# A change to a kernel

A Trainium2 kernel in raw Bass. Each change is traced through the code before it is run; then its result is given, and at the end why.

## The inputs

From the reference program:

~~~python
D_MODEL = 1024
BATCH = 1
SEQ = 512
DEPTH = 2
GRID_W = 64
CTX_LEN = 256
BLOCK_Q = 128
CHUNK = 128
ROPE_BASE = 10000.0
EPS = 1e-6
A_HEADS = 6
A_KV_HEADS = 2
A_GROUP = A_HEADS // A_KV_HEADS
A_HEAD_DIM = 64
A_WIDTH = A_HEADS * A_HEAD_DIM
B_GROUPS = 4
B_GROUP_DIM = 64
B_WIDTH = B_GROUPS * B_GROUP_DIM
C_HEADS = 4
C_QK_DIM = 48
C_V_DIM = 2 * C_QK_DIM
C_WIDTH = C_HEADS * C_V_DIM
MIX_WIDTH = A_WIDTH + B_WIDTH + C_WIDTH
IN_SIZES = (A_WIDTH, A_KV_HEADS * A_HEAD_DIM, A_KV_HEADS * A_HEAD_DIM,
            B_WIDTH, B_WIDTH,
            2 * C_HEADS * C_QK_DIM, 2 * C_HEADS * C_QK_DIM, C_WIDTH)
IN_WIDTH = 2304
D_FF = 2816
N_MOD = 9
kernel_name = "hymba_style_gqa_gmlp_diffattn_macaron_dit"
_drawn_inputs = setup_inputs
def setup_inputs(seed: int = 0) -> dict:
    key = jax.random.key(seed)
    ks = jax.random.split(key, 24)
    f32 = jnp.float32
    nrm = lambda k, shape, s: jax.random.normal(k, shape, f32) * s
    gain = lambda k, shape: 1.0 + 0.05 * jax.random.normal(k, shape, f32)
    return {
        "x": nrm(ks[0], (BATCH, SEQ, D_MODEL), 1.0),
        "c": nrm(ks[1], (BATCH, D_MODEL), 1.0),
        "ctx": nrm(ks[2], (BATCH, CTX_LEN, D_MODEL), 1.0),
        "c_ctx": nrm(ks[3], (D_MODEL,), 1.0),
        "w_mod": nrm(ks[4], (DEPTH, D_MODEL, N_MOD * D_MODEL), 0.5 * D_MODEL ** -0.5),
        "b_mod": nrm(ks[5], (DEPTH, N_MOD * D_MODEL), 0.02),
        "g_ffn1": gain(ks[6], (DEPTH, D_MODEL)),
        "w_ffn1_in": nrm(ks[7], (DEPTH, D_MODEL, 2 * D_FF), D_MODEL ** -0.5),
        "w_ffn1_out": nrm(ks[8], (DEPTH, D_FF, D_MODEL), D_FF ** -0.5),
        "g_mix": gain(ks[9], (DEPTH, D_MODEL)),
        "w_mix_in": nrm(ks[10], (DEPTH, D_MODEL, IN_WIDTH), D_MODEL ** -0.5),
        "w_mix_out": nrm(ks[11], (DEPTH, MIX_WIDTH, D_MODEL), MIX_WIDTH ** -0.5),
        "g_qnorm": gain(ks[12], (DEPTH, A_HEAD_DIM)),
        "g_knorm": gain(ks[13], (DEPTH, A_HEAD_DIM)),
        "g_vnorm": gain(ks[14], (DEPTH, B_WIDTH)),
        "w_spatial": nrm(ks[15], (DEPTH, B_GROUPS, CHUNK, CHUNK), CHUNK ** -0.5),
        "b_spatial": gain(ks[16], (DEPTH, B_GROUPS, CHUNK)),
        "lambda_vecs": nrm(ks[17], (DEPTH, 4, C_QK_DIM), 0.1),
        "g_subln": gain(ks[18], (DEPTH, C_V_DIM)),
        "g_ffn2": gain(ks[19], (DEPTH, D_MODEL)),
        "w_ffn2_in": nrm(ks[20], (DEPTH, D_MODEL, 2 * D_FF), D_MODEL ** -0.5),
        "w_ffn2_out": nrm(ks[21], (DEPTH, D_FF, D_MODEL), D_FF ** -0.5),
        "g_final": gain(ks[22], (D_MODEL,)),
    }
def setup_inputs(seed=0):
    import zlib
    import numpy as np
    out = dict(_drawn_inputs(seed))
    spreads = {}
    factors = {'g_ffn1': 5.155,
     'g_mix': 3.651,
     'g_qnorm': 8.0,
     'g_knorm': 8.0,
     'g_vnorm': 7.899,
     'b_spatial': 7.575,
     'g_subln': 21.244,
     'g_ffn2': 5.705}
    for name, (base, spread) in spreads.items():
        noise = np.random.default_rng([zlib.crc32(name.encode()), seed]).standard_normal(out[name].shape)
        drawn = base * np.exp(spread * noise) if base else spread * noise
        out[name] = __import__('jax').numpy.asarray(drawn.astype(out[name].dtype))
    for name, factor in factors.items():
        out[name] = (out[name] * factor).astype(out[name].dtype)
    return out
~~~

## The kernel

This version passes the check below. Parts that the changes do not touch are left out, as marked.

~~~python
from contextlib import ExitStack
import math
import numpy as np
import concourse.bass as bass
from concourse import mybir
F32 = mybir.dt.float32
F32R = mybir.dt.float32r
ALU = mybir.AluOpType
ACT = mybir.ActivationFunctionType
AX = mybir.AxisListType
ds = bass.ds
P = 128
D = 1024
KD = D // P
NLAT, NCTX = 512, 256
T = NLAT + NCTX
TT = T // P
TLAT = NLAT // P
DEPTH = 2
# ... lines 20 to 24 left out
HA, KVA, DA = 6, 2, 64
HC, DC, DV = 4, 48, 96
SLOT = 2048
IN_W = 2304
COLS = {"qa": 0, "ka": 384, "va": 512, "u": 640, "v": 896, "qc": 1152, "kc": 1536, "vc": 1920}
MIX_UNITS = ("v", "u", "va_vc", "vc", "qa", "qa_ka", "c0", "c1", "c2")
MIX_PIECES = {
# ... lines 32 to 36 left out
NMU = len(MIX_UNITS)
SC_A = DA ** -0.5
SC_C = DC ** -0.5
FFN_UNITS = sum(GROUPS) + 4 * len(GROUPS)
def mix_tiles(unit, last):
    return TLAT if last and unit in ("v", "u", "qa", "c0") else TT
# ... lines 43 to 49 left out
    last = l == DEPTH - 1
# ... lines 51 to 68 left out
        self.units, self.groups = [], []
# ... lines 70 to 75 left out
        self.n, self.ng, self.na = len(self.units), len(self.groups), HA * 2 * len(groups)
        self.nga = HA * len(groups)
# ... lines 78 to 87 left out
        for job in self.first_preps:
# ... lines 89 to 95 left out
    def job(self, i):
        return i if i < self.na else 2 * i - self.na
# ... lines 98 to 102 left out
        nk, k0 = self.keys(i)
# ... lines 104 to 121 left out
    last = l == DEPTH - 1
# ... lines 123 to 131 left out
        att = Attention(last)
# ... lines 133 to 138 left out
PHASES = plan_phases()
AT = []
# ... lines 141 to 148 left out
    units, tiles = 1, 0
    for kind, l, which in PHASES:
# ... lines 151 to 170 left out
    col, end = 256 * unit, 256 * unit + 256
# ... lines 172 to 182 left out
def build(nc, A, out):
    with ExitStack() as ctx:
        base = (nc.sbuf_base + 31) // 32 * 32
        top = nc.sbuf_usable_end
        def at(name, shape, dt, offset):
            n = 4
            for s in shape[1:]:
                n *= s
            assert base + offset + n <= top, (name, offset + n, top - base)
            return nc.alloc_sbuf_tensor_at(name, shape, dt, offset=base + offset)
        o = 0
        X = at("X", [P, KD, T], F32, o); o += 4 * KD * T
        XN_AT = o; o += 8 * KD * T
        R_AT = o; o += 16 * SLOT
        ST_AT = o; o += 8 * SLOT
        M_AT = o
        XN = at("XN", [P, 2, KD, T], F32R, XN_AT)
        XLOAD = at("XLOAD", [P, TT, D], F32, XN_AT)
        R = at("R", [P, 2, 2, SLOT], F32R, R_AT)
        ST = at("ST", [P, 2, SLOT], F32, ST_AT)
# ... lines 203 to 213 left out
        QA = at("QA", [P, TT, 512], F32, M_AT)
        QC = at("QC", [P, TT, 16, 64], F32, M_AT + 12288)
# ... lines 216 to 230 left out
        K1 = at("K1", [P, 2, T], F32R, R_AT + 24576)
        Q0 = at("Q0", [P, 2, T], F32R, M_AT + 73728)
# ... lines 233 to 238 stand in the diff
        OUTB = at("OUTB", [P, 4, D], F32, XN_AT)
        OJ = at("OJ", [P, 2, D], F32, XN_AT + 16384)
        GF = at("GF", [P, D], F32, XN_AT + 24576)
        o = M_AT + 73728 + 8 * T
        def const(name, shape, dt=F32):
            nonlocal o
            t = at(name, shape, dt, o)
            n = 4
            for s in shape[1:]:
                n *= s
            o += (n + 31) // 32 * 32
            return t
        IDENT = const("IDENT", [P, P])
        ONE = const("ONE", [P, 1])
        NEGH = const("NEGH", [P, 48])
        VEC = const("VEC", [P, 80])
        BM = const("BM", [P, 18 * KD])
        SCV = const("SCV", [P, KD, 2])
        MODS = const("MODS", [P, 18 * KD, 2])
        AA = const("AA", [P, KD, 2])
        GG = const("GG", [P, KD, 2])
        ROPA = const("ROPA", [P, 2, TLAT, DA])
        ROPC = const("ROPC", [P, 2, TLAT, DC])
        GQK = const("GQK", [P, 2, DA])
        GV = const("GV", [P, 256])
        GS = const("GS", [P, 1])
        RST = const("RST", [P, 8])
        MSQ = const("MSQ", [P, 8])
        MSS = const("MSS", [P, 8])
        SM = const("SM", [P, 64])
# ... lines 269 to 273 left out
        VSS = const("VSS", [P, 8])
# ... lines 275 to 279 left out
        FSS = const("FSS", [P, TLAT])
        FMS = const("FMS", [P, TLAT])
        FRS = const("FRS", [P, TLAT])
        PS = ctx.enter_context(nc.psum_tensor("PS", [P, 8, 512], F32))
        PF = PS[:, :, :].rearrange("p b n -> p (b n)")
        sems = {}
        def sem(name):
            s = ctx.enter_context(nc.semaphore(name))
            sems[name] = s
            return s
        w_landed = [sem("w_landed0"), sem("w_landed1")]
        w_hi, w_split, unit_done, evacuated = sem("w_hi"), sem("w_split"), sem("unit_done"), sem("evacuated")
        mw_landed = [sem("mw_landed0"), sem("mw_landed1")]
        ms_landed = [sem(f"ms_landed{i}") for i in range(3)]
        mr_done, mr_t = sem("mr_done"), sem("mr_t")
        ms_used, mac_done, acc_clear, fin_mm, mod_ready = (sem("ms_used"), sem("mac_done"), sem("acc_clear"),
                                                           sem("fin_mm"), sem("mod_ready"))
        gate_ready = sem("gate_ready")
        silu_done, h_hi, h_lo = sem("silu_done"), sem("h_hi"), sem("h_lo")
        sqa_done = sem("sqa_done")
        sq_done, ss_done, st_mm, ms_done, rstd_done = (sem("sq_done"), sem("ss_done"), sem("st_mm"),
                                                       sem("ms_done"), sem("rstd_done"))
        bc_mm, nt_done, ny_done, xn_hi, xn_lo, ab_done = (sem("bc_mm"), sem("nt_done"), sem("ny_done"),
                                                          sem("xn_hi"), sem("xn_lo"), sem("ab_done"))
        cst, vrow_in, vec_t, vec_ev, scv_done = (sem("cst"), sem("vrow_in"), sem("vec_t"), sem("vec_ev"),
                                                 sem("scv_done"))
        x_in, xt_mm, xt_ev, rope_in, layer_in = (sem("x_in"), sem("xt_mm"), sem("xt_ev"), sem("rope_in"),
                                                 sem("layer_in"))
        mix_mm, mix_act, mix_lo = sem("mix_mm"), sem("mix_act"), sem("mix_lo")
        ws_t, ws_hi, ws_lo = sem("ws_t"), sem("ws_hi"), sem("ws_lo")
        v_sq, v_ms, v_rstd, v_n, v_hi, v_lo = (sem("v_sq"), sem("v_ms"), sem("v_rstd"), sem("v_n"), sem("v_hi"),
                                               sem("v_lo"))
# ... lines 312 to 316 left out
        s_mm, mx_done, ex_done, p_done, t_mm, t_hi, t_lo = (sem("s_mm"), sem("mx_done"), sem("ex_done"),
                                                            sem("p_done"), sem("t_mm"), sem("t_hi"), sem("t_lo"))
        pv_mm, y_hi, y_lo = sem("pv_mm"), sem("y_hi"), sem("y_lo")
# ... lines 320 to 333 left out
        BC = PF[:, 3072:3072 + T]
# ... lines 335 to 356 left out
            part, h, tiles, _ = att.groups[g]
            return part, h, slice(tiles[0] * P, (tiles[-1] + 1) * P), 6 + g % 2 if part == "A" else 6
# ... lines 359 to 364 stand in the diff
        def parts(p, l, which):
            u, e, h, m, n = AT[p].get("units", 0), AT[p].get("evac", 0), 0, 0, 0
            out_ = []
            slots = module_slots(l, which)
            for g, size in enumerate(GROUPS):
# ... lines 370 to 374 left out
        def count(p, key):
            return AT[p].get(key, 0)
# ... lines 377 to 383 left out
        def next_is_prefetched(p, u):
            nxt = u + 1
            if nxt >= TOTAL["units"]:
                return False
            return not any(ph[0] == "out" and AT[i]["units"] == nxt for i, ph in enumerate(PHASES))
# ... lines 389 to 394 left out
        def _(sp):
# ... lines 396 to 425 left out
            for p, (kind, l, which) in enumerate(PHASES):
# ... lines 427 to 468 left out
                if kind == "mix":
                    u0 = count(p, "units")
                    for w, name in enumerate(MIX_UNITS):
                        u = u0 + w
                        slot_free(u)
                        if len(MIX_PIECES[name]) == 1:
                            c0, n = MIX_PIECES[name][0]
# ... lines 476 to 482 left out
                        if w == 1:
                            products_done(sp, u0 - 1)
                            sp.dma_start(GQK[:, 0, :], A["g_qnorm"][l].partition_broadcast(P)).then_inc(layer_in, 16)
                            sp.dma_start(GQK[:, 1, :], A["g_knorm"][l].partition_broadcast(P)).then_inc(layer_in, 16)
                            sp.dma_start(GV[:, :], A["g_vnorm"][l].partition_broadcast(P)).then_inc(layer_in, 16)
                            sp.dma_start(WSR[:, :, :], A["w_spatial"][l].rearrange("g p q -> p g q")) \
                                .then_inc(layer_in, 16)
# ... lines 490 to 500 stand in the diff
                            sp.dma_start(dst[b * 64:(b + 1) * 64, 0:3, :], src).then_inc(w_landed[u % 2], 16)
                        src = w_mo[l, 384:640, cols].rearrange("(j r) c -> r j c", r=P)
                        sp.dma_start(dst[:, 3:5, :], src).then_inc(w_landed[u % 2], 16)
                        src = w_mo[l, 640:1024, cols].rearrange("(j r) c -> r j c", r=DV)
                        sp.dma_start(dst[0:DV, 5:9, :], src).then_inc(w_landed[u % 2], 16)
            products_done(sp, TOTAL["units"] - 1)
            sp.dma_start(GF[:, :], A["g_final"].partition_broadcast(P)).then_inc(gf_in, 16)
            for t in range(TLAT):
                sp.wait_ge(f_n, t + 1)
# ... lines 510 to 512 left out
        def _(pool):
# ... lines 514 to 520 left out
            for p, (kind, l, which) in enumerate(PHASES):
                if kind == "norm":
# ... lines 523 to 540 left out
                    nt = tok // P
                    pool.tensor_tensor(RST[:, 0:nt], MSQ[:, 0:nt], NEGH[:, 0:nt], ALU.pow).then_inc(rstd_done, 1)
                if kind == "mix":
                    last = l == DEPTH - 1
# ... lines 545 to 562 left out
        def dve_mix(dve, p, l, last, link, split_lo):
            u0, n0, lo0 = count(p, "units"), count(p, "mix_mm"), count(p, "mix_lo")
            ntq = TLAT if last else TT
            tok = NLAT if last else T
            n = lo = 0
            for w, name in enumerate(MIX_UNITS):
                if w + 1 < NMU:
                    split_lo(u0 + w + 1)
                tiles = mix_tiles(name, last)
                if name == "v":
                    dve.wait_ge(layer_in, 80 * (l + 1))
                    link(dve.tensor_tensor(LVP[:, :, :], LV[:, 0:4:2, :], LV[:, 1:4:2, :], ALU.mult))
                    dve.tensor_reduce(LM[:, 0:2], LVP[:, :, :], AX.X, ALU.add).then_inc(lam_v, 1)
                    dve.wait_ge(ws_hi, l + 1)
                    dve.tensor_tensor(WST[:, 1, :, :], PS[:, 6, :].rearrange("p (g q) -> p g q", g=4),
                                      WST[:, 0, :, :].bitcast(F32), ALU.subtract).then_inc(ws_lo, 1)
                if name == "u":
                    dve.wait_ge(v_sq, count(p, "v_tiles") + ntq)
                    dve.tensor_scalar(VMS[:, 0:ntq], VSS[:, 0:ntq], 1.0 / 256, EPS, ALU.mult, ALU.add) \
# ... lines 582 to 654 left out
            sb, tb, hb, gb, cb = (count(p, k) for k in ("score", "tile", "half", "group", "yc"))
            def prep_lo(job):
                dst = prep_dst(job)
                for n, t0, m in prep_tiles(att, job):
                    dve.wait_ge(t_hi, hb + n + 1)
                    tok_ = slice(t0 * P, (t0 + m) * P)
                    for b in range(2):
                        rows = slice(64 * b, 64 * b + 64)
                        src = half_bank(n, m)[rows]
# ... lines 664 to 667 left out
                        else:
                            for half in ((rows,) if job[0] == "C" else (slice(0, 64), slice(64, 128))):
                                ins = dve.tensor_tensor(dst[b][half, 1, tok_], src,
                                                        dst[b][rows, 0, tok_].bitcast(F32), ALU.subtract)
                    ins.then_inc(t_lo, 1)
            def maxima(i, c):
                nk, k0 = att.keys(i)
                scale = SC_A if i < att.na else SC_C
                b, j = att.score_buf(i, c), att.col(i, c)
                dve.wait_ge(s_mm, sb + att.job(i) + c + 1)
                link(dve.tensor_reduce(SM[:, 12 + j:13 + j], PF[:, b * 1024:b * 1024 + nk], AX.X, ALU.max))
                dve.tensor_scalar(SM[:, j:j + 1], SM[:, 12 + j:13 + j], -scale, None, ALU.mult).then_inc(mx_done, 1)
            def weights(i):
                nk, k0 = att.keys(i)
                nc_, pb, j = att.comps(i), att.prob_buf(i, 0), att.col(i, 0)
                dve.wait_ge(ex_done, sb + att.job(i) + nc_)
                link(dve.reciprocal(SM[:, 8 + j:8 + j + nc_], SM[:, 4 + j:4 + j + nc_]))
                if nc_ == 1:
                    dve.tensor_scalar(PB[:, pb, 0:nk], PB[:, pb, 0:nk], SM[:, 8 + j:9 + j], None, ALU.mult) \
                        .then_inc(p_done, 1)
                else:
                    link(dve.tensor_scalar(PB[:, 3, 0:nk], PB[:, 3, 0:nk], SM[:, 9 + j:10 + j], LM[:, 5:6],
                                           ALU.mult, ALU.mult))
                    dve.scalar_tensor_tensor(PB[:, pb, 0:nk], PB[:, pb, 0:nk], SM[:, 8 + j:9 + j],
                                             PB[:, 3, 0:nk], ALU.mult, ALU.subtract).then_inc(p_done, 1)
            for job in att.first_preps:
                prep_lo(job)
            for i in att.steps:
                if 0 <= i + 1 < att.n:
                    weights(i + 1)
                if 0 <= i + 3 < att.n:
                    maxima(i + 3, 0)
                g = att.ends(i, 4)
                if g is not None and g < att.nga:
                    part, h, toks, bank = y_places(att, g)
                    rows = slice(64 * (h // 3), 64 * (h // 3) + 64)
                    dve.wait_ge(y_hi, gb + g + 1)
                    dve.tensor_tensor(Y[rows, 1, h % 3, toks], PS[rows, bank, 0:2 * P],
                                      Y[rows, 0, h % 3, toks].bitcast(F32), ALU.subtract).then_inc(y_lo, 1)
                g = att.ends(i, 4)
                if g is not None and g >= att.nga:
                    dve.wait_ge(yst_mm, cb + g - att.nga + 1)
# ... lines 710 to 718 left out
                if g is not None and g >= att.nga:
                    part, h, toks, bank = y_places(att, g)
                    dve.wait_ge(y_hi, gb + g + 1)
                    dve.tensor_tensor(Y[0:DV, 1, 3 + h, toks], YSQ[0:DV, g % 2, :],
                                      Y[0:DV, 0, 3 + h, toks].bitcast(F32), ALU.subtract).then_inc(y_lo, 1)
                if 0 <= i < att.n:
                    g = att.units[i][2]
                    q0 = (att.units[i][3] % 2) * P
                    for n, a, m in att.parts(i):
                        dve.wait_ge(t_hi, hb + n + 1)
                        dve.tensor_tensor(PT[:, g % 2, 1, a:a + m, q0:q0 + P],
                                          half_bank(n, m).rearrange("p (k q) -> p k q", q=P),
                                          PT[:, g % 2, 0, a:a + m, q0:q0 + P].bitcast(F32), ALU.subtract) \
                            .then_inc(t_lo, 1)
                if att.na <= i + 3 < att.n:
# ... lines 734 to 739 stand in the diff
            b = ROT[:, 1, 0:heads * d].rearrange("p (h d) -> p h d", d=d)
            dve.tensor_tensor(a, x, cos.unsqueeze(1).broadcast_to([P, heads, d]), ALU.mult)
# ... lines 742 to 749 left out
        def pe_mix(pe, p, l, last, passes):
            u0, n0, lo0 = count(p, "units"), count(p, "mix_mm"), count(p, "mix_lo")
# ... lines 752 to 811 left out
            sb, tb, hb, gb, cb = (count(p, k) for k in ("score", "tile", "half", "group", "yc"))
# ... lines 813 to 827 left out
            def scores(i):
                part, h, g, t = att.units[i]
                nk, k0 = att.keys(i)
                if i == 0 or att.units[i - 1][:2] != (part, h):
                    pe.wait_ge(t_lo, hb + att.needs(i))
                for c in range(att.comps(i)):
                    b, n = att.score_buf(i, c), att.job(i) + c
                    if n >= 2:
                        pe.wait_ge(ex_done, sb + n - 1)
                    if part == "A":
                        q, k = prep_dst(("A", "q", h // 2))[h % 2], (K0, K1)[h // 3]
                    else:
                        q, k = c_q(h)[c], c_k(h)[c]
                    q = q[:, t * P:(t + 1) * P]
                    second = h % 2 if part == "A" else c
                    hi = slice(64 * second, 64 * second + 64)
                    for j0 in range(0, nk, 512):
                        jn = min(512, nk - j0)
                        dst = PF[:, b * 1024 + j0:b * 1024 + j0 + jn]
                        pe.matmul(dst, q[hi], k[hi, 1, k0 + j0:k0 + j0 + jn], start=True, stop=False)
                        ins = pe.matmul(dst, q, k[:, 0, k0 + j0:k0 + j0 + jn], start=False, stop=True)
                    ins.then_inc(s_mm, 1)
            def transposes(i, b):
                pe.wait_ge(p_done, tb + i + 1)
                nk, k0 = att.keys(i)
# ... lines 853 to 859 left out
            def values(g):
                part, h, tiles, final = att.groups[g]
                nk, k0 = att.keys(final)
# ... lines 863 to 868 left out
                rows = P if part == "A" else DV
# ... lines 870 to 879 left out
            for i in att.steps:
                if att.na <= i + 3 < att.n:
                    scores(i + 3)
                g, early = att.ends(i, 1), ("C", "q", 1) in att.preps.get(i, [])
                if g is not None and early:
                    values(g)
                for job in att.preps.get(i, []):
                    prep(job)
                if 0 <= i + 1 < att.n:
                    transposes(i + 1, 0)
                if i + 4 < att.na:
                    scores(i + 4)
                if 0 <= i + 1 < att.n:
                    transposes(i + 1, 1)
                if g is not None and not early:
                    values(g)
                g = att.ends(i, 3)
                if g is not None and g >= att.nga:
                    pe.wait_ge(yr_done, cb + g - att.nga + 1)
                    if g == att.nga:
                        pe.wait_ge(y_lo, gb + g)
                    else:
                        pe.wait_ge(yn_done, cb + g - att.nga)
# ... lines 903 to 915 left out
        def _(act):
            def split_hi(u, it=None):
# ... lines 918 to 925 stand in the diff
                ins = act.activation(SCV[:, :, i], VEC[:, i * KD:(i + 1) * KD], ACT.Silu)
            ins.then_inc(scv_done, 1)
            for p, (kind, l, which) in enumerate(PHASES):
                last = l == DEPTH - 1
                if kind == "norm":
# ... lines 931 to 944 left out
                    for k in range(KD):
# ... lines 946 to 948 left out
                        ins = act.activation(NY[:, k % 2, 0:NLAT], NT[:, k % 2, 0:NLAT], ACT.Identity,
                                             scale=AA[:, k, 0:1], bias=MODS[:, shift + k, 0:1])
                        if both:
                            ins = act.activation(NY[:, k % 2, NLAT:T], NT[:, k % 2, NLAT:T], ACT.Identity,
                                                 scale=AA[:, k, 1:2], bias=MODS[:, shift + k, 1:2])
# ... lines 954 to 975 left out
                if kind == "mix":
                    u0, n0 = count(p, "units"), count(p, "mix_mm")
                    n = 0
                    for w, name in enumerate(MIX_UNITS):
                        if w + 1 < NMU:
                            split_hi(u0 + w + 1)
                        if name == "va_vc":
                            act.wait_ge(v_n, l + 1)
                            nt = TLAT if last else TT
                            act.activation(VN[:, 0, 0:nt, :], VF[:, 0:nt, :], ACT.Copy).then_inc(v_hi, 1)
                        for t in range(mix_tiles(name, last)):
# ... lines 987 to 992 left out
                            elif name == "va_vc":
                                act.activation(VA[:, 0, t, :], b[:, 0:128], ACT.Copy)
                                act.activation(VC[:, 0, t, 0:128], b[:, 128:256], ACT.Copy).then_inc(mix_act, 1)
                            elif name == "vc":
                                act.activation(VC[:, 0, t, 128:384], b, ACT.Copy).then_inc(mix_act, 1)
                            elif name == "qa":
                                act.activation(QA[:, t, 0:256], b, ACT.Copy).then_inc(mix_act, 1)
                            elif name == "qa_ka":
                                act.activation(QA[:, t, 256:512], b, ACT.Copy).then_inc(mix_act, 1)
                            else:
                                for c0, h0, hn, j0, jn in c_pieces(int(name[1])):
                                    ins = act.activation(
                                        QC[:, t, h0:h0 + 2 * hn - 1:2, j0:j0 + jn],
                                        b[:, c0:c0 + hn * jn].rearrange("p (h j) -> p h j", j=jn), ACT.Copy)
                                ins.then_inc(mix_act, 1)
                            if name == "v":
                                act.wait_ge(mix_act, n0 + n + 1)
                                act.activation(VJ[:, t, :], VF[:, t, :], ACT.Square,
                                               accum_out=VSS[:, t:t + 1]).then_inc(v_sq, 1)
                            n += 1
                        if name == "v":
                            act.wait_ge(ws_t, l + 1)
                            act.activation(WST[:, 0, :, :], PS[:, 6, :].rearrange("p (g q) -> p g q", g=4),
                                           ACT.Copy).then_inc(ws_hi, 1)
# ... lines 1017 to 1024 left out
                    sb, tb, hb, gb, cb = (count(p, k) for k in ("score", "tile", "half", "group", "yc"))
                    def prep_hi(job):
                        dst = prep_dst(job)
                        for n, t0, m in prep_tiles(att, job):
                            act.wait_ge(t_mm, hb + n + 1)
                            tok_ = slice(t0 * P, (t0 + m) * P)
                            for b in range(2):
                                rows = slice(64 * b, 64 * b + 64)
                                src = half_bank(n, m)[rows]
# ... lines 1034 to 1039 left out
                    def exps(i, c):
                        nk, k0 = att.keys(i)
                        b, pb, j = att.score_buf(i, c), att.prob_buf(i, c), att.col(i, c)
                        act.wait_ge(mx_done, sb + att.job(i) + c + 1)
                        if c and i > att.na:
                            act.wait_ge(p_done, tb + i)
                        act.activation(PB[:, pb, 0:nk], PF[:, b * 1024:b * 1024 + nk], ACT.Exp,
                                       scale=SC_A if i < att.na else SC_C, bias=SM[:, j:j + 1],
                                       accum_out=SM[:, 4 + j:5 + j]).then_inc(ex_done, 1)
                    for job in att.first_preps:
                        prep_hi(job)
                    for i in att.steps:
                        if 0 <= i + 2 < att.n:
                            exps(i + 2, 0)
                        g = att.ends(i, 3)
                        if g is not None:
                            part, h, toks, bank = y_places(att, g)
                            act.wait_ge(pv_mm, gb + g + 1)
                            if part == "A":
                                rows = slice(64 * (h // 3), 64 * (h // 3) + 64)
# ... lines 1060 to 1067 left out
                        if 0 <= i < att.n:
# ... lines 1069 to 1072 left out
                            for n, a, m in att.parts(i):
                                act.wait_ge(t_mm, hb + n + 1)
                                act.activation(PT[:, g % 2, 0, a:a + m, q0:q0 + P],
                                               half_bank(n, m).rearrange("p (k q) -> p k q", q=P),
                                               ACT.Copy).then_inc(t_hi, 1)
                        if att.na <= i + 2 < att.n:
# ... lines 1079 to 1084 stand in the diff
                            act.wait_ge(yn_done, cb + g - att.nga + 1)
                            act.activation(Y[0:DV, 0, 3 + h, toks], YSQ[0:DV, g % 2, :], ACT.Copy) \
# ... lines 1087 to 1094 stand in the diff
                act.wait_ge(f_t, t + 1)
                if t >= 2:
                    act.wait_ge(f_sq, t - 1)
                act.activation(OJ[:, t % 2, :], PF[:, 1024 * (t % 2):1024 * (t % 2) + D], ACT.Square,
                               accum_out=FSS[:, t:t + 1]).then_inc(f_sq, 1)
        @block.vector
        def _(dve):
            steps = [0]
            def link(ins):
                steps[0] += 1
                ins.then_inc(dve_step, 1)
# ... lines 1106 to 1114 stand in the diff
                dve.wait_ge(mac_done, piece + 1 if it is None else piece + 1 + 2 * it)
                for v in range(2):
                    col = SCV[:, k, v:v + 1] if it is None else SCV[:, ds(2 * it + k, 1), v:v + 1]
                    ins = dve.scalar_tensor_tensor(ACC[:, v, :], MW[:, slot, :], col, ACC[:, v, :], ALU.mult, ALU.add)
# ... lines 1119 to 1122 left out
            def finish_module(q, n, place=FN):
                dve.wait_ge(fin_mm, n + 1)
                dve.tensor_tensor(MODS[:, q * KD:(q + 1) * KD, :], place.rearrange("p (k v) -> p k v", v=2),
                                  BM[:, q * KD:(q + 1) * KD].unsqueeze(2).broadcast_to([P, KD, 2]), ALU.add) \
                    .then_inc(mod_ready, 1)
                dve.wait_ge(mod_ready, n + 2)
            dve.wait_ge(vec_t, 1)
            dve.tensor_copy(VEC[:, :], PS[:, 0, 0:80]).then_inc(h_lo, 1)
            dve.tensor_copy(BM[:, 0:72], PS[:, 1, 0:72]).then_inc(mac_done, 1)
            dve.tensor_copy(BM[:, 72:144], PS[:, 1, 128:200]).then_inc(vec_ev, 1)
            dve.wait_ge(vec_ev, 1)
            for k in range(KD):
                dve.wait_ge(xt_mm, k + 1)
                b = 2048 if k % 2 else 1024
                dve.tensor_copy(X[:, k, :], PF[:, b:b + T]).then_inc(xt_ev, 1)
# ... lines 1138 to 1147 left out
            for p, (kind, l, which) in enumerate(PHASES):
                last = l == DEPTH - 1
                if kind == "norm":
                    both = has_ctx("norm", l, which)
                    tok = T if both else NLAT
                    nt = tok // P
                    sc = (NMOD * l + 3 * which + 1) * KD
                    gcol = 16 + 16 * which + KD * l
                    dve.scalar_tensor_tensor(AA[:, :, :], MODS[:, sc:sc + KD, :], 1.0,
                                             VEC[:, gcol:gcol + KD].unsqueeze(2).broadcast_to([P, KD, 2]),
                                             ALU.add, ALU.mult).then_inc(ab_done, 1)
                    dve.wait_ge(st_mm, count(p, "stat") + 1)
                    link(dve.tensor_reduce(MSS[:, 0:nt], MS7.rearrange("p (a t) -> p t a", t=8)[:, 0:nt, :], AX.X,
                                           ALU.add))
                    dve.tensor_scalar(MSQ[:, 0:nt], MSS[:, 0:nt], 1.0 / D, EPS, ALU.mult, ALU.add).then_inc(ms_done, 1)
                    dve.wait_ge(bc_mm, count(p, "stat") + 1)
                    def scaled(k):
                        if k >= 2:
                            dve.wait_ge(ny_done, count(p, "ny") + k - 1)
                        dve.tensor_tensor(NT[:, k % 2, 0:tok], X[:, k, 0:tok], BC[:, 0:tok], ALU.mult) \
                            .then_inc(nt_done, 1)
# ... lines 1169 to 1180 left out
                if kind == "ffn":
# ... lines 1182 to 1185 left out
                    for g, part, u0, e0, h0, n, q in parts(p, l, which):
# ... lines 1187 to 1219 left out
                        for i in range(n):
# ... lines 1221 to 1228 left out
                            for b, lat, cx in ((0, a_lat, a_ctx), (1, b_lat, b_ctx)):
# ... lines 1230 to 1232 left out
                                if both:
                                    ins = dve.scalar_tensor_tensor(X[:, m, NLAT:T], cx, GG[:, m, 1:2],
                                                                   X[:, m, NLAT:T], ALU.mult, ALU.add)
                            ins.then_inc(evacuated, 1)
                if kind == "mix":
# ... lines 1238 to 1248 stand in the diff
                        ins = dve.scalar_tensor_tensor(X[:, m, 0:NLAT], a_lat, MODS[:, gate + m, 0:1],
                                                       X[:, m, 0:NLAT], ALU.mult, ALU.add)
                        if not last:
                            ins = dve.scalar_tensor_tensor(X[:, m, NLAT:T], a_ctx, MODS[:, gate + m, 1:2],
# ... lines 1253 to 1255 left out
            dve.tensor_scalar(FMS[:, :], FSS[:, :], 1.0 / D, EPS, ALU.mult, ALU.add).then_inc(f_ms, 1)
# ... lines 1257 to 1263 left out
        def _(pe):
# ... lines 1265 to 1330 left out
            for p, (kind, l, which) in enumerate(PHASES):
                last = l == DEPTH - 1
                if kind == "norm":
                    nt = (T if has_ctx("norm", l, which) else NLAT) // P
                    pe.wait_ge(mod_ready, count(p, "fin") + (norm_module(p) is None))
                    for a in range(3):
                        if a == 0:
                            pe.wait_ge(ss_done, count(p, "ss") + KD - 2)
                        else:
                            pe.wait_ge(sqa_done, count(p, "sqa") + a)
                        for t in range(nt):
                            src = SS[:, t * P:(t + 1) * P] if a == 0 else SQA[:, a - 1, t * P:(t + 1) * P]
                            ins = pe.matmul(MS7[:, 8 * a + t:8 * a + t + 1], src, ONE[:, :], start=True, stop=True)
                    ins.then_inc(st_mm, 1)
                    pe.wait_ge(rstd_done, count(p, "stat") + 1)
                    for t in range(nt):
                        ins = pe.matmul(BC[:, t * P:(t + 1) * P], RST[:, t:t + 1].broadcast_to([P, P]), IDENT[:, :],
                                        start=True, stop=True)
                    ins.then_inc(bc_mm, 1)
                    if norm_module(p) is not None:
                        finish_module(count(p, "fin") - 1, FN5)
                if kind == "ffn":
                    both = has_ctx("ffn", l, which)
                    xl0 = AT[p]["xl"]
# ... lines 1355 to 1383 left out
                if kind == "out":
                    u0, e0 = count(p, "units"), count(p, "evac")
                    def y_part(hl, k, s):
                        if k < 3:
                            return Y[:, hl, k, stream(s)]
                        if k < 5:
                            return YB[:, hl, k - 3, stream(s)]
                        return Y[:, hl, k - 2, stream(s)]
                    for m in range(KD):
# ... lines 1393 to 1399 stand in the diff
                    if r or t >= 2:
                        if 4 * r + t - 2 < TLAT:
# ... lines 1402 to 1424 left out
def kernel(**inputs):
# ... lines 1426 to 1430 left out
    A = {name: nc.dram_tensor(name, a.shape, mybir.dt.from_np(a.dtype), kind="ExternalInput").ap()
# ... lines 1432 to 1435 left out
~~~

## The check

Each version is built for the chip and then run in the instruction-level simulator with its race detector on. The run must end, and the outputs must be finite and agree with the reference within bounds. A version can fail by a data race, a semaphore race, a deadlock, NaN or inf, wrong values, a read of memory that it has not written, or a refusal by the build. The simulator fills memory that was never written with NaN and refuses most reads of bytes that still belong to an earlier tile.

## Change 1, to the kernel above

~~~diff
--- before.py
+++ after.py
@@ -233,6 +233,8 @@
         Q1 = at("Q1", [P, 2, T], F32R, M_AT + 36864)
         QB = at("QB", [P, 2, 2, T], F32R, XN_AT + 3 * 4 * T)
         K23 = at("K23", [P, 2, 2, T], F32R, M_AT)
+        OST = at("OST", [P, 2, 9 * P], F32, M_AT)
+        OR = at("OR", [P, 2, 2, 9 * P], F32R, M_AT + 12288)
         PB = at("PB", [P, 4, T], F32, ST_AT)
         YRAW = at("YRAW", [P, 2, 2 * P], F32, ST_AT + 12288)
         YSQ = at("YSQ", [P, 2, 2 * P], F32, ST_AT + 14336)
@@ -359,6 +361,9 @@
         def prep_tiles(att, job):
             nt = TT if job[1] == "k" or att.ng > 20 else TLAT
             return [(att.half[job] + b, b * (nt // 2), nt // 2) for b in range(2)]
+        def stage_ring(u):
+            out_phase = any(ph[0] == "out" and 0 <= u - AT[i]["units"] < KD for i, ph in enumerate(PHASES))
+            return (OST, OR) if out_phase else (ST, R)
         def products_done(eng, u, it=None):
             name, value = UNIT_DONE[u] if u >= 0 else ("unit_done", u + 2)
             eng.wait_ge(sems[name], value if it is None else value + 2 * it)
@@ -490,11 +495,13 @@
                             sp.dma_start(LV[:, :, :], A["lambda_vecs"][l].partition_broadcast(P)).then_inc(layer_in, 16)
                 if kind == "out":
                     u0 = count(p, "units")
-                    sp.wait_ge(y_lo, count(p, "group"))
+                    att = Attention(l == DEPTH - 1)
+                    third = max(i for i, x in enumerate(att.units) if x[:2] == ("C", 2))
+                    sp.wait_ge(s_mm, count(p - 1, "score") + att.job(third) + 2)
                     for m in range(KD):
                         u = u0 + m
                         slot_free(u)
-                        dst = ST[:, u % 2, 0:9 * P].rearrange("p (k c) -> p k c", c=P)
+                        dst = OST[:, u % 2, :].rearrange("p (k c) -> p k c", c=P)
                         cols = slice(m * P, (m + 1) * P)
                         for b in range(2):
                             src = w_mo[l, b * 192:(b + 1) * 192, cols].rearrange("(j r) c -> r j c", r=DA)
@@ -734,6 +741,8 @@
                     maxima(i + 3, 1)
                 for job in att.preps.get(i, []):
                     prep_lo(job)
+                if i in (att.n - 1, att.n):
+                    split_lo(u0 + NMU + i - (att.n - 1))
         def rotate(dve, link, x, cos, sin, heads, d):
             m = d // 4
             a = ROT[:, 0, 0:heads * d].rearrange("p (h d) -> p h d", d=d)
@@ -918,8 +927,9 @@
                 act.wait_ge(w_landed[u % 2], LANDED[u] if it is None else LANDED[u] + 32 * it)
                 if u >= 2 or it is not None:
                     products_done(act, u - 2, it)
+                src, dst = stage_ring(u)
                 for r, a, b in UNIT_WORDS[u]:
-                    ins = act.activation(R[0:r, 0, u % 2, a:b], ST[0:r, u % 2, a:b], ACT.Copy)
+                    ins = act.activation(dst[0:r, 0, u % 2, a:b], src[0:r, u % 2, a:b], ACT.Copy)
                 ins.then_inc(w_hi, 1)
             act.wait_ge(vec_ev, 1)
             for i in range(2):
@@ -1079,6 +1089,8 @@
                             exps(i + 2, 1)
                         for job in att.preps.get(i, []):
                             prep_hi(job)
+                        if i in (att.n - 1, att.n):
+                            split_hi(u0 + NMU + i - (att.n - 1))
                         g = att.ends(i, 5)
                         if g is not None and g >= att.nga:
                             part, h, toks, bank = y_places(att, g)
@@ -1087,8 +1099,7 @@
                                 .then_inc(y_hi, 1)
                 if kind == "out":
                     u0 = count(p, "units")
-                    split_hi(u0)
-                    for m in range(KD):
+                    for m in range(1, KD):
                         if next_is_prefetched(p, u0 + m):
                             split_hi(u0 + m + 1)
             for t in range(TLAT):
@@ -1106,9 +1117,10 @@
                 dve.wait_ge(dve_step, steps[0])
             def split_lo(u, it=None):
                 dve.wait_ge(w_hi, u + 1 if it is None else u + 1 + 2 * it)
+                src, dst = stage_ring(u)
                 for r, a, b in UNIT_WORDS[u]:
-                    ins = dve.tensor_tensor(R[0:r, 1, u % 2, a:b], ST[0:r, u % 2, a:b],
-                                            R[0:r, 0, u % 2, a:b].bitcast(F32), ALU.subtract)
+                    ins = dve.tensor_tensor(dst[0:r, 1, u % 2, a:b], src[0:r, u % 2, a:b],
+                                            dst[0:r, 0, u % 2, a:b].bitcast(F32), ALU.subtract)
                 ins.then_inc(w_split, 1)
             def mod_piece(slot, k, piece, it=None):
                 dve.wait_ge(mw_landed[slot], 16 * (piece // 2 + 1) if it is None else 16 * (piece // 2 + 1) + 16 * it)
@@ -1238,11 +1250,10 @@
                     dve_mix(dve, p, l, last, link, split_lo)
                 if kind == "out":
                     u0, e0 = count(p, "units"), count(p, "evac")
-                    split_lo(u0)
                     gate = (NMOD * l + 5) * KD
                     for m in range(KD):
                         u = u0 + m
-                        if next_is_prefetched(p, u):
+                        if m >= 1 and next_is_prefetched(p, u):
                             split_lo(u + 1)
                         products_done(dve, u)
                         a_lat, a_ctx, b_ctx, b_lat = set_views((e0 + m) % 2)
@@ -1393,7 +1404,7 @@
                         slot = (u0 + m) % 2
                         unit(u0 + m, e0 + m, lambda k, s: y_part(0, k, s), lambda k, s: y_part(1, k, s), 9, not last,
                              blocks=1, rows=lambda k: P if k < 5 else DV,
-                             col=lambda hl, k, b: R[:, hl, slot, k * P:(k + 1) * P])
+                             col=lambda hl, k, b: OR[:, hl, slot, k * P:(k + 1) * P])
             pe.wait_ge(evacuated, TOTAL["evac"])
             for r in range(2):
                 for t in range(TLAT):
~~~

### Trace

1. Hunks in order.
 - New `OST` [P,2,1152] F32 at `M_AT`; `OR` [P,2,2,1152] F32R at `M_AT + 12288`.
 - `stage_ring(u)` chooses (`OST`,`OR`) for the 8 units of an out phase, otherwise (`ST`,`R`).
 - SP out phase: `sp.wait_ge(y_lo, count(p, "group"))` is removed. A wait on `s_mm` up to the last score of C head 2 replaces it. The DMA target becomes `OST`.
 - DVE attention loop: `split_lo` of out units 0 and 1 at `i = n-1` and `n`.
 - ACT `split_hi` goes through `stage_ring`; ACT attention loop: the same two splits.
 - ACT out phase: the leading split is dropped and the loop starts at m=1.
 - DVE `split_lo` goes through `stage_ring`; DVE out phase: the leading split is dropped, with an `m >= 1` guard.
 - PE out phase: weights come from `OR`.

2. Bytes. `OST` is 2·1152·4 = 9216, offsets 0 to 9216. `OR` is 4·1152·4 = 18432, offsets 12288 to 30720. `K23` is 4·768·4 = 12288, offsets 0 to 12288. `QA` is 6·512·4 = 12288, offsets 0 to 12288. `QC` is 24576, offsets 12288 to 36864. `Q1` starts at 36864. So `OST` covers `K23`/`QA` and `OR` covers `QC`. There is no growth, since Q0 lies higher at 73728.

3. Does the DMA into `OST` hit a live `K23`? `scores` does `ins.then_inc(s_mm, 1)` once per component. For unit `third`, component 0 brings the count to score + job + 1 and component 1 to score + job + 2, which is the value waited for. PE matmuls complete in program order, so all reads of head 2's keys are finished. Whether head 3 uses `K23` is in `c_k`, which is left out. An A unit uses `(K0, K1)[h // 3]` to the end of part A, so head 0 plausibly needs `K23`, and an alternation puts head 2 there and head 3 back on K0/K1. No fault can be read from it.

4. Does `OR` hit a live `QC`? `QC` feeds the transposes of the C preps. ACT reaches its split at `i = n-1` after every `prep_hi`, each with `act.wait_ge(t_mm, hb + n + 1)`, so those transposes have completed. DVE writes the low half after `w_hi`. That closes it.

5. Deadlock? Split of u0 on ACT needs `w_landed`, hence SP, hence scores of head 2 (issued well before step n-1) and `slot_free` on a mix unit. `products_done(u - 2)` names mix units 7 and 8, already multiplied. DVE at n-1 waits `w_hi`, which ACT raises after its `t_hi` of the same step; ACT does not need DVE's later work there. No cycle appears.

6. Are the splits counted once each? Attention handles u0 and u0+1. The ACT loop m=1..7 handles u0+2 to u0+8, and the DVE loop does the same. m=7 gives u0+8, for which `stage_ring` returns `ST`,`R`. `w_hi` and `w_split` keep the same order. Slots: u0+2 overwrites the slot of u0 after `products_done(act, u - 2)`. Sound.

7. Unwritten words? Out DMAs fill columns 0 to 3 by 64-row halves, 3 to 5 on 128 rows, and 5 to 9 on 96 rows. The matmul uses `rows=lambda k: P if k < 5 else DV`, matching. `UNIT_WORDS` is left out but unchanged, and its slices must fit the same 1152 words. ACT and DVE operands are the same kinds as before, in SBUF.

8. Now the removed wait. `sp.wait_ge(y_lo, count(p, "group"))` held back the DMA until every group's `Y` high and low halves were written. Out-phase PE reads `Y[:, hl, k, stream(s)]` for k<3 and `Y[:, hl, k - 2, stream(s)]` for k=5..8, so k=8 reads `Y[..., 6, ...]`, which is C head 3. Which wait ordered that read before? The PE text from `if kind == "out":` through `for m in range(KD):` to `unit(...)` is printed in full: no wait on `y_lo` is in it. The old chain was y_lo, DMA, `w_landed`, `w_hi`, `w_split`, then the PE unit. In that chain the weight DMA itself carried the order, and DVE also ran `split_lo(u0)` only after all of `dve_mix`.

9. Does the new chain still carry it? Split of u0 on DVE sits at `i = n-1`, of u0+1 at `i = n`. The last C group ends with unit n-1. Its steps are keyed by `att.ends(i, 3)` on ACT for the raw copy, `att.ends(i, 4)` on DVE for statistics, and `att.ends(i, 5)` on ACT for `Y[0:DV, 0, 3 + h, toks]`. Read as a lag, these fall at about n+2, n+3 and n+4, and the `y_lo` subtract follows that ACT copy through `dve.wait_ge(y_hi, gb + g + 1)`. All are after both new splits in their queues. Thus `w_split` for u0 and u0+1 says nothing about the last group's `Y`.

10. Does PE's own queue hold it? In the last attention steps PE does `pe.wait_ge(yr_done, cb + g - att.nga + 1)` and `pe.wait_ge(yn_done, cb + g - att.nga)`. With g the last group, the `yn_done` value covers only the group before it. Then, per the printed lines, it goes into out unit 0. `pe.wait_ge(y_lo, gb + g)` at `g == att.nga` covers part A only. So at u0, k=8, PE may read `Y[0:DV, 0, 6, last tokens]` while ACT has not yet written it, and the low part while DVE has not. Nothing printed orders the two.

11. Could an unseen line close this? PE lines 903 to 915 and the body of `unit` are left out. The old code needed no such wait there, and the change adds none. A leftover wait there would save the version.

12. A related place: out units write PSUM, and attention's last readers, among them DVE's work on head 3's normalisation, used to be finished under the same `y_lo` chain. The views are left out, so whether there is an exposure here cannot be read off.

13. Later reuse of `ST` (over `PB`, `YSQ`) by unit u0+8 goes through `slot_free`, whose body is left out. If it follows the split of u0+6, that split comes late in DVE's out phase, after all of `dve_mix`. No fault is shown.

14. Weighing: layout, counts and progress hold. The certain gap among printed lines is the lost order between the last `Y` writes by ACT and DVE and PE's out matmuls, which a race detector would report as unordered accesses before any value is compared. The forecast is a data race, with doubt left only for a wait among the unprinted PE lines.

Verdict before the run: it fails with a data race (chance of passing: 24 in 100).

### Result

The version failed with a data race.

~~~text
RaceCondition: Single-core race (core 0)
READ(Y_79) without proper synchronization with prior op WRITE(Y_79) which is DVE instruction #977, but this READ is only synchronized with DVE instructions through #976.
Prior Instruction I-6124 : DVE TensorTensor wait:S[y_hi]>=29 out=[dt.float32r@Y_79_set+10240:[[10752, 96], [1, 256]]] in=[dt.float32@YSQ_91_set:[[512, 96], [1, 256]], dt.float32@Y_79_set+4864:[[10752, 96], [1, 256]]] op=AluOpType.subtract  update:S[y_lo]++1
Current Instruction I-13681 :  PE Matmult out=[dt.float32@PS_set:[[4096, 128], [1, 512]]] in=[dt.float32r@Y_79_set+9984:[[10752, 96], [1, 512]], dt.float32r@OR_88_set+2176:[[4608, 96], [1, 128]]] start_tensor_calc=False stop_tensor_calc=False tile_size=(128, 128) tile_position=(0, 0) 
~~~

## Trying a fix

Steps 8 to 10 found this. `Y_79_set+9984` is the low half of slice 6, tokens 0 to 511; DVE #977 (`y_hi`>=29) writes its tokens 256 to 511. PE must itself wait for every group's `y_lo`; restoring SP's wait would delay the prefetch again.

~~~diff
--- before.py
+++ after.py
@@ -1401,4 +1401,5 @@
                             return YB[:, hl, k - 3, stream(s)]
                         return Y[:, hl, k - 2, stream(s)]
+                    pe.wait_ge(y_lo, count(p, "group"))
                     for m in range(KD):
                         slot = (u0 + m) % 2
~~~

DVE raises `y_lo` after waiting for the group's `y_hi`, so the full count orders both halves of `Y`, and the last attention work on PSUM, before the first out matmul. The value is the one SP used. Neither ACT nor DVE needs an out product to finish attention, so no cycle appears. The remaining risk is a second race: `OST` over `K23` if head 3 still reads it, or a reuse of `ST` in a left-out line. Chance of passing: 84 in 100.

The patched version passed the check.

The run bears out that a PE wait on `y_lo` closes the race, and the check found no second fault behind it; the patched version was not run on a chip. It cures the fault and keeps the `OST` prefetch. It gives up some overlap: slices k<5 wait for the C groups too. The try's "must itself wait" is too strong, since a split placed after the last `y_lo` could carry the order.

## Why change 1 failed

A read on one engine needs a semaphore path from the write on another. Before the change, `sp.wait_ge(y_lo, count(p, "group"))` held back the weight DMA, and the PE inherited that order through the landed and split counts. The change released that DMA on an `s_mm` count of head 2 and put the splits of the first two out units at steps `n-1` and `n` of attention, so those counts no longer cover the last writes of `Y`.

A chip is exposed too: the Trainium skill's architecture page says engines synchronise only through semaphores. The stale read itself was not run.

The trace in hindsight. Steps 8 to 10 decided it.

Step 10 names the last group, "last tokens"; the reported write is that of the 29th group (g = 28, from `gb + g + 1`), likely the one before last in layer 0, and it is the low half by DVE. By the trace's own lags, that group too can finish after the early splits. The ACT half of the claim in steps 10 and 14 is not in the message.

Step 9's lags are a reading of left-out code, and steps 3, 12 and 13 rest on left-out lines. The pass of the patched version showed no fault at those places. Step 11's doubt is settled: no unseen line closed the order.

To carry over. When a prefetch DMA is released earlier by dropping a semaphore wait, list every later access that was ordered through that DMA, not only those to the buffer it overwrites, and find for each a chain of waits that still orders it on its own engine.
